# A change to a kernel

A Trainium2 kernel in Tile. Each change is traced through the code before it is run; then its result is given, and at the end why.

## The inputs

From the reference program:

~~~python
D_MODEL = 1024
BATCH = 1
SEQ = 256
DEPTH = 1
MOBA_HEADS = 8
MOBA_HEAD_DIM = 64
MOBA_BLOCK = 256
MOBA_TOPK = 3
MOBA_Q_CHUNK = 16
MOBA_WIDTH = MOBA_HEADS * MOBA_HEAD_DIM
DIFF_HEADS = 4
DIFF_HEAD_DIM = 64
DIFF_Q_BLOCK = 128
DIFF_WIDTH = DIFF_HEADS * 2 * DIFF_HEAD_DIM
N_BRANCHES = 2
IN_COLS = 3 * MOBA_WIDTH + 3 * DIFF_WIDTH + N_BRANCHES * D_MODEL
D_FF = -(-8 * D_MODEL // (3 * 256)) * 256
NORM_EPS = 1e-6
SUBLN_EPS = 1e-5
ALIBI_MAX_BIAS = 8.0
NEG = -1e30
kernel_name = 'hybrid_moba_diffattn_gated_sandwich_block'
_drawn_inputs = setup_inputs
def setup_inputs(seed: int = 0) -> dict:
    key = jax.random.key(seed)
    ks = jax.random.split(key, 17)
    L, D = DEPTH, D_MODEL
    def normal(k, shape, scale):
        return jax.random.normal(k, shape, dtype=jnp.float32) * scale
    def gain(k, n):
        return 1.0 + normal(k, (L, n), 0.05)
    return {
        'x': normal(ks[0], (BATCH, SEQ, D), 1.0),
        'norm_mix_pre_g': gain(ks[1], D),
        'w_in': normal(ks[2], (L, D, IN_COLS), D ** -0.5),
        'w_branch_a': normal(ks[3], (L, MOBA_WIDTH, D), MOBA_WIDTH ** -0.5),
        'w_branch_b': normal(ks[4], (L, DIFF_WIDTH, D), DIFF_WIDTH ** -0.5),
        'lam_q1': normal(ks[5], (L, DIFF_HEAD_DIM), 0.1),
        'lam_k1': normal(ks[6], (L, DIFF_HEAD_DIM), 0.1),
        'lam_q2': normal(ks[7], (L, DIFF_HEAD_DIM), 0.1),
        'lam_k2': normal(ks[8], (L, DIFF_HEAD_DIM), 0.1),
        'diff_subln_g': gain(ks[9], 2 * DIFF_HEAD_DIM),
        'w_out': normal(ks[10], (L, D, D), D ** -0.5),
        'norm_mix_post_g': gain(ks[11], D),
        'norm_ffn_pre_g': gain(ks[12], D),
        'w_gate': normal(ks[13], (L, D, D_FF), D ** -0.5),
        'w_up': normal(ks[14], (L, D, D_FF), D ** -0.5),
        'w_down': normal(ks[15], (L, D_FF, D), D_FF ** -0.5),
        'norm_ffn_post_g': gain(ks[16], D),
    }
def setup_inputs(seed=0):
    import zlib
    import numpy as np
    out = dict(_drawn_inputs(seed))
    spreads = {}
    factors = {}
    for name, (base, spread) in spreads.items():
        noise = np.random.default_rng([zlib.crc32(name.encode()), seed]).standard_normal(out[name].shape)
        drawn = base * np.exp(spread * noise) if base else spread * noise
        out[name] = __import__('jax').numpy.asarray(drawn.astype(out[name].dtype))
    for name, factor in factors.items():
        out[name] = (out[name] * factor).astype(out[name].dtype)
    return out
~~~

## The kernel

This version passes the check below. Parts that the changes do not touch are left out, as marked.

~~~python
import math
from contextlib import ExitStack
import numpy as np
import concourse.bass as bass
import concourse.tile as tile
from concourse import mybir
from concourse.masks import make_identity
from concourse._compat import with_exitstack
import concourse._compat as _compat
def _quiet(msg, *args, **kwargs):
    pass
_compat.warn_once_per_call_stack = _quiet
_compat.log.warn_once_per_call_stack = _quiet
F32 = mybir.dt.float32
F32R = mybir.dt.float32r
BF16 = mybir.dt.bfloat16
AF = mybir.ActivationFunctionType
OP = mybir.AluOpType
AX = mybir.AxisListType
P = 128
D = 1024
S = 256
NT = S // P
KT = D // P
HD = 64
NPAIR = 8
DFF = 2816
NFF = DFF // P
NORM_EPS = 1e-6
SUBLN_EPS = 1e-5
LAM_INIT = 0.8 - 0.6 * math.exp(-0.3 * 0)
MASK = -1e30
GROUPS = [2, 0, 1, 5, 3, 4, 6, 7, 8, 9]
AHEAD = 4
MAN = 14
RAMP = [1,1,1,1,1,1,1,2,2,2,2,2,3,3,4,4]
NST = 2
SMW = 12
MOBA = [25,31,36,42]
DIFF = [48,54,60,66]
RBW = 4
WB = 5
RB = 7
NWARM = 13
NAT = 4
UNITS = [("R", 4), ("W", 6), ("R", 10), ("W", 12), ("R", 16), ("W", 18)]
def _slopes():
    n = 12
    sl = [float(np.float32(2.0 ** (-8.0 * i / n))) for i in range(1, n + 1)]
    diff = [2, 5, 8, 11]
    moba = [i for i in range(n) if i not in diff]
    return [sl[i] for i in moba] + [sl[i] for i in diff]
@with_exitstack
def tile_hybrid_block(
# ... lines 55 to 68 left out
    norm_ffn_pre_g: bass.AP,
    w_gate: bass.AP,
    w_up: bass.AP,
    w_down: bass.AP,
    norm_ffn_post_g: bass.AP,
    out: bass.AP,
):
    nc = tc.nc
    PSUM = bass.MemoryType.PSUM
    ctx.enter_context(tc.manual_schedule(engines={mybir.EngineType.PE, mybir.EngineType.SP}))
    const = ctx.enter_context(tc.tile_pool(name="const", bufs=1))
    wpool = ctx.enter_context(tc.tile_pool(name="wpool", bufs=WB))
    work = ctx.enter_context(tc.tile_pool(name="work", bufs=2))
    psum = ctx.enter_context(tc.tile_pool(name="psum", bufs=1, space=PSUM))
    def page(i, name, dt=F32):
        return const.tile([P, 1024], dt, tag=f"g{i}", name=name)
    turn = []
    def ps(tag):
        if tag == "s":
            turn.append(tag)
            tag = "s" + "ab"[len(turn) % 2]
        return psum.tile([P, 512], F32, tag=tag, bufs={"acc": 4}.get(tag, 1), name=tag)
    gran, jobs, job_of, extra, place = {}, [], {}, [], {}
    raw_order, page_order, raw_home, free = [], [], [], []
    cur = dict(raw=0, page=0, job=0, extra=0)
    there = []
    def raw_of(views, a, home="raw", name=None, behind=None):
        return dict(views=views, a=a, uses=0, home=home, there=False, pair=(), more=(), name=name, behind=behind)
    def rows(w, r0, nr, c0, ncol):
        return w[0, r0:r0 + nr * P, c0:c0 + ncol].rearrange("(a p) c -> p a c", p=P)
    def raw1(w, r0, nr, c0, ncol):
        return raw_of([(slice(0, ncol), rows(w, r0, nr, c0, ncol))], nr)
    def touch(r):
        if not r["there"]:
            r["there"] = True
            (page_order if r["home"] == "page" else raw_order).append(r)
    def use(*rs):
        for r in rs:
            touch(r)
            r["uses"] += 1
    def release(*rs):
        for r in rs:
            r["uses"] -= 1
            if not r["uses"] and r["home"] == "page":
                free.append(r["page"])
        load_raws()
    def add_job(fn, keys=()):
        jobs.append(fn)
        for k in keys:
            job_of[k] = len(jobs)
    def load_raw(r):
        if r["home"] == "page":
            r["page"] = free.pop(0)
            t = page(r["page"], "wpage")
        else:
            t = wpool.tile([P, 1024], F32, tag="raw", name="wraw", bufs=RB)
            raw_home.append(r)
        r["flat"] = t
        r["tile"] = t.rearrange("p (a c) -> p a c", a=r["a"])
        cur[r["home"]] += 1
        there.append(r["name"])
    def load_raws():
        while cur["raw"] < len(raw_order) and (len(raw_home) < RB or not raw_home[-RB]["uses"]):
            load(raw_order[cur["raw"]])
        while cur["page"] < len(page_order) and free and page_order[cur["page"]]["behind"] in (None, *there):
            load(page_order[cur["page"]])
    def load(r):
        load_raw(r)
        for c, v in r["views"]:
            nc.sync.dma_start(r["tile"][:, :, c], v)
        for n in range(max(len(q["more"]) for q in r["pair"]) if r["pair"] else 0):
            for q in r["pair"]:
                nc.gpsimd.dma_start(q["tile"], q["more"][n], accum_op=OP.add)
    def granule(n):
        g = gran[n]
        if g["hi"] is None:
            if n in place:
                g["hi"], g["lo"] = place[n]()
            else:
                g["hi"] = wpool.tile([P, 1024], F32R, tag="hi", name="whi")
                g["lo"] = wpool.tile([P, 1024], F32R, tag="lo", name="wlo")
        return g
    HALF = [slice(0, 512), slice(512, 1024)]
    def split_part(n, c, copy=None):
        g = granule(n)
        src, hi, lo = [t[:, c] for t in (g["raw"]["flat"], g["hi"], g["lo"])]
        if copy is None:
            nc.scalar.activation(hi, src, AF.Copy)
        else:
            copy(hi, src)
        nc.vector.tensor_tensor(lo, src, hi.bitcast(F32), op=OP.subtract)
        release(g["raw"])
    def new_gran(n, r):
        gran[n] = dict(raw=r, a=r["a"], hi=None, lo=None)
    def job_split(n, r, halves=None):
        if n not in gran:
            new_gran(n, r)
        if halves is None:
            use(r)
            add_job(lambda: split_part(n, slice(0, 1024)), [(n, 0), (n, 1)])
        for h in halves or ():
            use(r)
            add_job(lambda h=h: split_part(n, HALF[h]), [(n, h)])
    def split_to(n):
        while cur["job"] < min(n, len(jobs)):
            cur["job"] += 1
            jobs[cur["job"] - 1]()
    def W(n):
        g = gran[n]
        return [t.rearrange("p (a c) -> p a c", a=g["a"]) for t in (g["hi"], g["lo"])]
    def mm3(dst, l, r, start, stop, **kw):
        (lh, ll), (rh, rl) = l, r
        nc.tensor.matmul(dst, lh, rh, start=start, stop=False, **kw)
        nc.tensor.matmul(dst, lh, rl, start=False, stop=False, **kw)
        nc.tensor.matmul(dst, ll, rh, start=False, stop=stop, **kw)
    def split(src, hi, lo, scale=None):
        if scale is None:
            nc.scalar.activation(hi, src, AF.Copy)
            nc.vector.tensor_tensor(lo, src, hi.bitcast(F32), op=OP.subtract)
        else:
            nc.scalar.activation(hi, src, AF.Copy, scale=scale)
            nc.vector.scalar_tensor_tensor(lo, src, scale, hi.bitcast(F32), op0=OP.mult, op1=OP.subtract)
    for g in GROUPS:
        for kc in range(4):
            job_split(("p", g, kc), raw1(w_in, kc * 2 * P, 2, g * 512, 512), (0, 1))
    mix_order = [("ab", 0), ("ab", 1), ("ab", 2), ("z", 0), ("ab", 3), ("z", 1), ("ab", 4), ("z", 2), ("ab", 5),
                 ("ab", 6), ("ab", 7), ("z", 3)]
    zr = [raw1(w_out, k * P, 1, 0, 1024) for k in range(KT)]
    for n, i in mix_order:
        if n == "z":
            job_split((n, i), zr[i])
        elif i % 2 == 0:
            for s, w in enumerate((w_branch_a, w_branch_b)):
                job_split((n, i // 2, s), raw1(w, 0, 4, i * P, 256))
    for h in range(2):
        for k in range(4, KT):
            job_split(("z", k), zr[k], (h,))
    nr = {(nm, kc): raw1(w, kc * 2 * P, 2, 0, NAT * P) for nm, w in (("gn", w_gate), ("un", w_up)) for kc in range(4)}
    for kc in range(2):
        new_gran(("gn", kc), nr["gn", kc])
        for j in range(2):
            use(nr["gn", kc])
            extra.append((("gn", kc), HALF[j]))
    for kc in range(2, 4):
        job_split(("gn", kc), nr["gn", kc], (0, 1))
    job_split(("un", 0), nr["un", 0], (0, 1))
    NTAIL = 4
    dr = [raw1(w_down, f * P, 1, 0, 1024) for f in range(NFF)]
    for f in range(NFF):
        dr[f]["name"] = ("d", f)
    wsum, sjobs = {}, []
    def job_add(dst, a, b):
        use(a, b)
        touch(dst)
        def f():
            nc.vector.tensor_tensor(dst["flat"], a["flat"], b["flat"], op=OP.add)
            release(a, b)
        add_job(f)
    def job_more(r):
        add_job(lambda: nc.gpsimd.dma_start(r["tile"], r["then"], accum_op=OP.add))
    def raws_of_W(f):
        def v(w, k0, i):
            return rows(w, (k0 + 2 * i) * P, 2, f * P, 512)
        def two(*wk, behind=None):
            p = [raw_of([(slice(0, 512), v(*wk[0], i))], 2, "page", behind=behind) for i in range(2)]
            for i in range(2):
                p[i]["more"] = [v(*x, i) for x in wk[1:]]
            p[1]["pair"] = p if wk[1:] else ()
            return p
        first = f == UNITS[1][1]
        b = {"11": two((w_gate, 0), behind=("d", 0) if first else None),
             "T1": two((w_gate, 0), (w_up, 0), behind=("d", 1) if first else None),
             "T3": two((w_up, 0), (w_up, 4), behind=("d", 1) if first else None),
             "22": two((w_up, 4), behind=("d", 3) if first else None), "21": two((w_gate, 4))}
        b["T2"] = b["T4"] = b["11"]
        for i in range(2):
            b["11"][i]["then"] = v(w_gate, 4, i)
        return b
    def units_before(i):
        k, f0 = UNITS[i]
        if i == 0:
            return list(range(NAT))
        kb, fb = UNITS[i - 1]
        return list(range(fb, fb + (4 if kb == "W" else 2)))
    sjobs = [raw_of([], 2, "page") for i in range(4)]
    def s_jobs(*ns):
        def f():
            if ns[0] == 0:
                use(*sjobs)
            for n in ns:
                add_job(lambda n=n: s_step(n))
        return [f]
    def plan_W(i):
        zs = [("z", f) for f in units_before(i)]
        if len(zs) == 2:
            return ["11", "T1", "T2", zs[0], "22", "T3"] + \
                (["21", zs[1], "T4"] if i < len(UNITS) - 1 else ["21", "T4", zs[1]])
        return ["11", "T1", "T2", zs[0], "22", zs[1], "T3", zs[2], "21"] + \
            ([zs[3], "T4"] if i < len(UNITS) - 1 else ["T4", zs[3]])
    for ui, (kind, f0) in enumerate(UNITS):
        if kind == "R":
            rr = [raw_of([(slice(0, 256), rows(w_gate, 2 * kc * P, 2, f0 * P, 256)),
                          (slice(256, 512), rows(w_up, 2 * kc * P, 2, f0 * P, 256))], 2) for kc in range(4)]
            todo = [lambda kc=kc: job_split(("r", f0, kc), rr[kc]) for kc in range(4)]
            if ui == 0:
                uns = [lambda kc=kc: job_split(("un", kc), nr["un", kc]) for kc in range(1, 4)]
                todo = uns[0:1] + s_jobs(0) + uns[1:2] + s_jobs(1) + uns[2:3] + s_jobs(2, 3, 4, 5) + todo[0:2] + \
                    s_jobs(6) + todo[2:3] + s_jobs(7, 8) + todo[3:4]
            todo += [lambda i=i: job_split(("d", i), dr[i]) for i in units_before(ui)]
        else:
            b, todo = raws_of_W(f0), []
            for n in ("11", "T1", "T3", "22", "21"):
                for r in b[n]:
                    touch(r)
            for n in plan_W(ui):
                if n[0] == "z":
                    todo.append(lambda f=n[1]: job_split(("d", f), dr[f]))
                    continue
                for i in range(2):
                    if n == "T1":
                        todo.append(lambda i=i: job_split(("T1", f0, i), b["T1"][i]))
                        todo.append(lambda i=i: job_add(b["T2"][i], b["11"][i], b["T3"][i]))
                    else:
                        todo.append(lambda n=n, i=i: job_split((n, f0, i), b[n][i]))
                    if n == "T2":
                        todo.append(lambda i=i: job_more(b["T2"][i]))
        for f in todo:
            f()
    for f in range(NFF - NTAIL, NFF):
        job_split(("d", f), dr[f])
    active = []
    def run(slots, ahead, starts={}):
        need = [max([job_of[h] for h in s["need"] if h in job_of], default=0) for s in slots]
        for i, s in enumerate(slots):
            split_to(max(need[:i + 1 + ahead(i)], default=0))
            for th in starts.get(i, []):
                active.append(th)
            s["pe"]()
            for f in s.get("post", []):
                f()
            for th in list(active) if not s.get("short") else ():
                try:
                    next(th)
                except StopIteration:
                    active.remove(th)
    def granules_ahead(slots, n, most, late):
        def f(i):
            j, seen = i + 1, set()
            while j < len(slots) and j - i <= most:
                seen |= {x for x, _ in slots[j]["need"]} - {x for x, _ in slots[i]["need"]}
                if len(seen) > n - (i >= len(slots) - late):
                    break
                j += 1
            return j - i - 1
        return f
    E = mybir.EngineType
    order = tc.manual_schedule(engines={E.Activation, E.DVE, E.Pool})
    order.__enter__()
    grow = const.tile([17, P], F32, tag="grow", name="grow")
    warm = const.tile([P, 2 * P], BF16, tag="warm", name="warm")
    nc.vector.memset(warm, 0.0)
    first = work.tile([P, 1], F32, tag="zs", name="first")
    nc.vector.memset(first, 0.0)
    nc.scalar.activation(first, first, AF.Copy)
    xt = const.tile([P, NT, D], F32, tag="xt", name="xt")
    def load_x(k0, n):
        cs = slice(k0 * P, (k0 + n) * P)
        nc.sync.dma_start(xt[:, :, cs], x[0, :, cs].rearrange("(t p) c -> p t c", p=P))
    def load_raw_parts(i):
        r = raw_order[i]
        load_raw(r)
        v = r["views"][0][1]
        return [lambda a=a: nc.sync.dma_start(r["tile"][:, a, :], v[:, a, :]) for a in range(r["a"])]
    nc.sync.dma_start(grow[0:8, :], norm_mix_pre_g.rearrange("o (k p) -> (o k) p", p=P))
    load_x(0, 1)
    parts = load_raw_parts(0)
    parts[0]()
    load_x(1, 1)
    parts[1]()
    load_x(2, 2)
    for f in load_raw_parts(1):
        f()
    load_x(4, 2)
    for f in load_raw_parts(2):
        f()
    load_x(6, 2)
    load_raws()
    ident = const.tile([P, P], F32, tag="ident", name="ident")
    make_identity(nc, ident)
    mhalf = const.tile([P, 1], F32, tag="mhalf", name="mhalf")
    nc.gpsimd.memset(mhalf, -0.5)
    ones = const.tile([P, P], F32, tag="ones", name="ones")
    nc.gpsimd.memset(ones, 1.0)
    def keep_warm(n, b=None):
        b = ps("t") if b is None else b
        for _ in range(n):
            nc.tensor.matmul(b[:, 0:2 * P], warm[:, 0:P], warm, start=True, stop=True)
    wb = ps("pv")
    keep_warm(NWARM, wb)
    gT = const.tile([P, 17], F32, tag="gT", name="gT")
    def gains(a, b):
        pg = ps("t")
        nc.tensor.transpose(pg[:, 0:b - a], grow[a:b, :], ident[a:b, a:b])
        nc.vector.tensor_copy(gT[:, a:b], pg[:, 0:b - a])
    def rstd(ms, n, eps, pool_tag, second=None):
        e = work.tile([P, 2], F32, tag="rs_e", name="rs_e", bufs=4)
        r = const.tile([P, 2], F32, tag=pool_tag, name=pool_tag) if pool_tag else \
            work.tile([P, 2], F32, tag="rs_r", name="rs_r", bufs=4)
        if second is None:
            nc.vector.tensor_scalar(e[:, 0:n], ms, eps, None, op0=OP.add)
        else:
            nc.vector.scalar_tensor_tensor(e[:, 0:n], ms, eps, second, op0=OP.add, op1=OP.add)
        nc.gpsimd.tensor_tensor(r[:, 0:n], e[:, 0:n], mhalf.to_broadcast([P, n]) if n > 1 else mhalf, op=OP.pow)
        return r
    def mean_sq(src, dst):
        scr = work.tile([P, D], BF16, tag="scr", name="scr", bufs=1)[:, 0:src.shape[1]]
        nc.scalar.activation(scr, src, AF.Square, scale=1.0 / math.sqrt(D), accum_out=dst)
    def row_bcast(r, dst):
        b = ps("t")
        for t in range(NT):
            dg = work.tile([P, P], F32, tag="dg", name="dg")
            nc.vector.tensor_scalar(dg, ident, r[:, t:t + 1], None, op0=OP.mult)
            nc.tensor.matmul(b[:, t * P:(t + 1) * P], ones, dg, start=True, stop=True)
        nc.vector.tensor_copy(dst, b[:, 0:S])
    hTh = const.tile([P, KT, S], F32R, tag="hTh", name="hTh")
    hTl = const.tile([P, KT, S], F32R, tag="hTl", name="hTl")
    def x_T(k):
        b = ps("s")
        for t in range(NT):
            nc.tensor.transpose(b[:, t * P:(t + 1) * P], xt[:, t, k * P:(k + 1) * P], ident)
        return b
    def x_split(k, b):
        split(b[:, 0:S], hTh[:, k, :], hTl[:, k, :], scale=gT[:, k:k + 1])
    gains(0, 8)
    b0 = x_T(0)
    keep_warm(3, wb)
    nc.scalar.activation(hTh[:, 0, :], b0[:, 0:S], AF.Copy, scale=gT[:, 0:1])
    split_part(("p", GROUPS[0], 0), HALF[0], copy=nc.vector.tensor_copy)
    cur["job"] = 1
    nc.vector.scalar_tensor_tensor(hTl[:, 0, :], b0[:, 0:S], gT[:, 0:1], hTh[:, 0, :].bitcast(F32), op0=OP.mult,
                                   op1=OP.subtract)
    def second():
        b1 = x_T(1)
        x_split(1, b1)
        split_to(2)
    def x_thread():
        nxt = x_T(2)
        for k in range(2, KT):
            b, nxt = nxt, x_T(k + 1) if k + 1 < KT else None
            x_split(k, b)
            yield
    ms1 = const.tile([P, 2, 2], F32, tag="ms1", name="ms1")
    R1 = const.tile([P, S], F32, tag="R1", name="R1")
    rs1 = []
    def norm_thread():
        for h in range(2):
            for t in range(NT):
                mean_sq(xt[:, t, h * 512:(h + 1) * 512], ms1[:, h, t:t + 1])
                yield
        rs1.append(rstd(ms1[:, 0, :], 2, NORM_EPS, "rs1", second=ms1[:, 1, :]))
        for _ in range(RBW):
            yield
        row_bcast(rs1[0], R1)
    slopes = _slopes()
    bias_ = [page(i, "bias").rearrange("p (h q) -> p h q", h=4) for i in range(3)]
    kt_ = [[page(3 + 2 * v + i, "kbd", F32R).rearrange("p (a m q) -> p a m q", a=2, m=2) for i in range(2)]
           for v in range(2)]
    kbd = [[kt_[v][p // 2][:, p % 2, :, :] for v in range(2)] for p in range(4)]
    def bias_thread():
# ... lines 438 to 440 left out
      nd = work.tile([P, S], F32, tag="fv", name="nd")
# ... lines 442 to 449 left out
    lam = const.tile([P, 2], F32, tag="lam", name="lam")[:, 0:1]
    def small_thread():
        lv = work.tile([P, 4, HD], F32, tag="fv", name="lv")
# ... lines 453 to 458 left out
        lp = work.tile([P, 2, HD], F32, tag="lp", name="lp", bufs=1)
        nc.vector.tensor_tensor(lp, lv[:, 0:2, :], lv[:, 2:4, :], op=OP.mult)
        lsum = work.tile([P, 2], F32, tag="rs_e", name="lsum", bufs=4)
        nc.vector.tensor_reduce(lsum, lp, axis=AX.X, op=OP.add)
        lexp = work.tile([P, 2], F32, tag="rs_r", name="lexp", bufs=4)
# ... lines 464 to 469 left out
    qT = {}
    vh, vl = [page(7 + v, "vhl", F32R).rearrange("p (t c) -> p t c", t=NT) for v in range(2)]
    dv = page(9, "dv").rearrange("p (t c) -> p t c", t=NT)
    gate_ = [page(10 + i, "gate").rearrange("p (c s q) -> p c s q", c=2, s=2) for i in range(4)]
    gate = [gate_[c // 2][:, c % 2, :, :] for c in range(KT)]
    def ev_q(base):
        def f(c, a):
            q = work.tile([P, S], F32, tag="qf", name="q", bufs=2)
            nc.vector.tensor_tensor(q, a, R1, op=OP.mult)
            qhl = work.tile([P, 2, S], F32R, tag="q", name="q", bufs=6)
            qT[base + c] = (qhl[:, 0, :], qhl[:, 1, :])
            split(q, *qT[base + c])
        return f
    def ev_k(c, a):
        kf = work.tile([P, S], F32, tag="qf", name="kf", bufs=2)
        nc.vector.tensor_tensor(kf, a, R1, op=OP.mult)
        for m in range(2):
            r = slice(m * HD, (m + 1) * HD)
            split(kf[r, :], *[k[r, m, :] for k in kbd[c]])
    def ev_mv(t, a):
        split(a, vh[:, t, :], vl[:, t, :], scale=rs1[0][:, t:t + 1])
    def ev_dv(t, a):
        nc.scalar.activation(dv[:, t, :], a, AF.Copy, scale=rs1[0][:, t:t + 1])
    def ev_gate(base, s):
        def f(c, a):
            nc.vector.tensor_tensor(gate[base + c][:, s, :], a, R1, op=OP.mult)
        return f
    def group_T(g, evac):
        acc, out_ = [], []
        def pe(kc, i):
            if kc == 0:
                acc.extend(ps("acc") for _ in range(2))
            w = W(("p", g, kc))
            for c, j in [(c, j) for c in (2 * i, 2 * i + 1) for j in range(2)]:
                k = kc * 2 + j
                mm3(acc[c][:, 0:S], [t[:, j, c * P:(c + 1) * P] for t in w],
                    (hTh[:, k, :], hTl[:, k, :]), start=k == 0, stop=k == KT - 1)
        for kc in range(4):
            for i in range(2):
                need = [(("p", g, kc), j) for j in range(2)]
                post = [lambda c=c: evac(c, acc[c][:, 0:S]) for c in (2 * i, 2 * i + 1)] if kc == 3 else []
                out_.append(dict(pe=lambda kc=kc, i=i: pe(kc, i), need=need, post=post))
        return out_
    late = []
    def group_N(g, evac, first=False):
        acc, out_ = [], []
        def pe(kc, i):
            if not acc:
                acc.extend(ps("acc") for _ in range(NT))
            by_k = first and kc < 3
            tj = [(t, i) for t in range(NT)] if by_k else [(i, j) for j in range(2)]
            for n in range(3):
                for t, j in tj:
# ... lines 523 to 525 left out
                    l, r = [(hTh, wh), (hTl, wh), (hTh, wl)][n]
                    nc.tensor.matmul(acc[t], l[:, k, ts_], r, start=k == 0 and n == 0,
                                     stop=k == KT - 1 and n == 2)
                if first and kc == i == n == 0:
                    second()
        for kc in range(4):
            for i in range(2):
                n = ("p", g, kc)
                need = [(n, i)] if first and kc < 3 else [(n, 0), (n, 1)]
                done = [i] if kc == 3 and not first else []
                post = [lambda t=t: evac(t, acc[t]) for t in done]
                out_.append(dict(pe=lambda kc=kc, i=i: pe(kc, i), need=need, post=post))
        if first:
            late.append(lambda: [evac(t, acc[t]) for t in range(NT)])
        return out_
    yh, yl = {}, {}
    for nm in "ab":
        yh[nm], yl[nm] = [page(14 + 2 * "ab".index(nm) + v, f"y{nm}", F32R).rearrange("p (k q) -> p k q", k=4)
                          for v in range(2)]
    def maps(p):
        sb, es, rcs = {}, {}, {}
        for t in (1, 0):
            n = P * (t + 1)
            sb[t] = ps("s")
            mm3(sb[t][:, 0:2 * n], [q[:, t * P:(t + 1) * P] for q in qT[p]], [k[:, :, 0:n] for k in kbd[p % 4]],
                start=True, stop=True)
        yield
        for t in (1, 0):
            yield
            n = P * (t + 1)
            e = work.tile([P, 2, S], F32, tag="e", name="e", bufs=4)
            nmx = work.tile([P, 2], F32, tag="nmx", name="nmx", bufs=4)
            sm = work.tile([P, 2], F32, tag="sm", name="sm", bufs=4)
            rc = work.tile([P, 2], F32, tag="rc", name="rc", bufs=4)
            for m in range(2):
                h = 2 * p + m if p < 4 else 8 + p - 4
                nc.vector.tensor_tensor_reduce(e[:, m, 0:n], sb[t][:, m * n:(m + 1) * n], bias_[h // 4][:, h % 4, S - n:S],
                                               op0=OP.add, op1=OP.min, scale=-0.125, scalar=3e38,
                                               accum_out=nmx[:, m:m + 1])
# ... lines 565 to 569 left out
    def moba(p):
# ... lines 571 to 580 left out
        for kt in range(NT):
            nq = NT - kt
            b = ps("t" if kt == 0 else "pv")[:, 0:2 * nq * P].rearrange("p (m q) -> p m q", m=2)
            for m in range(2):
                for t in range(kt, NT):
                    nc.tensor.transpose(b[:, m, (t - kt) * P:(t - kt + 1) * P], es[t][:, m, kt * P:(kt + 1) * P],
                                        ident)
            pt.append(b)
        pp = []
        for kt in range(NT):
            yield
            nq = NT - kt
            h = work.tile([P, 2, nq * P], F32R, tag=f"ph{kt}", name="ph", bufs=1)
            l = work.tile([P, 2, nq * P], F32R, tag=f"pl{kt}", name="pl", bufs=1)
            split(pt[kt], h, l)
            pp.append((h, l))
        yield
        yield
# ... lines 599 to 606 left out
    def diff(p):
# ... lines 608 to 625 left out
        aT = work.tile([P, 3 * P], F32, tag="ph0", name="aT", bufs=1)
# ... lines 627 to 633 left out
        ms = work.tile([P, 2], F32, tag="dms", name="dms", bufs=2)
        scr = work.tile([P, P], BF16, tag="scr", name="dscr", bufs=1)
# ... lines 636 to 641 left out
        yn = work.tile([P, S], F32, tag="pl0", name="yn", bufs=1)
# ... lines 643 to 650 left out
        split(b[:, 0:S], yh["b"][:, hd, :], yl["b"][:, hd, :], scale=gT[:, 16:17])
    slots = group_N(2, ev_mv, first=True) + group_T(0, ev_q(0)) + group_T(1, ev_k)
    slots[8]["post"] = late
    slots += group_N(5, ev_dv) + group_T(3, ev_q(4)) + group_T(4, ev_k)
    for s in range(2):
        for g in range(2):
            slots += group_T(6 + 2 * s + g, ev_gate(4 * g, s))
    starts = {0: [x_thread()], NST: [norm_thread()], 8: [bias_thread()], 7: [small_thread()]}
    for p in range(4):
        starts[MOBA[p]] = [moba(p)]
        starts[DIFF[p]] = [diff(4 + p)]
    run(slots[:MAN], lambda i: RAMP[i], starts)
    order.__exit__(None, None, None)
    run(slots[MAN:], lambda i: AHEAD, {i - MAN: v for i, v in starts.items()})
    while active:
        for th in list(active):
# ... lines 667 to 670 left out
    def post_gain(v):
        g = const.tile([P, D], F32, tag="gp", name="gp")
        nc.sync.dma_start(g, bass.AP(tensor=v.tensor, offset=v.offset, ap=[[0, P], [1, D]]))
        return g
    gp1 = post_gain(norm_mix_post_g)
    mT = [[page((0, 1, 2, 7)[2 * v + i], "mT", F32R).rearrange("p (k q) -> p k q", k=4) for v in range(2)]
          for i in range(2)]
    free.extend([8, 9])
    side = ["s", "s", "t", "pv"]
    def sig(c):
        nc.scalar.activation(gate[c], gate[c], AF.Sigmoid)
    def ab_slots(c):
        bank = []
        def pe(s):
            if s == 0:
                bank.append(ps(side[c % 4]))
            wh, wl = [v[:, :, (c % 2) * P:(c % 2 + 1) * P] for v in W(("ab", c // 2, s))]
            nm = "ab"[s]
            for k in range(4):
                mm3(bank[0][:, s * S:(s + 1) * S], (wh[:, k, :], wl[:, k, :]),
                    (yh[nm][:, k, :], yl[nm][:, k, :]), start=k == 0, stop=k == 3)
        def post():
            pr = work.tile([P, 2, S], F32, tag="e", name="pr", bufs=4)
            nc.vector.tensor_tensor(pr.rearrange("p a q -> p (a q)"), bank[0],
                                    gate[c].rearrange("p a q -> p (a q)"), op=OP.mult)
            mg = work.tile([P, S], F32, tag="mg", name="mg")
            nc.vector.tensor_tensor(mg, pr[:, 0, :], pr[:, 1, :], op=OP.add)
            split(mg, *[m[:, c % 4, :] for m in mT[c // 4]])
        return [dict(pe=lambda: pe(0), need=[(("ab", c // 2, 0), 0)], post=[lambda: sig(c + 1)] if c + 1 < KT else []),
                dict(pe=lambda: pe(1), need=[(("ab", c // 2, 1), 0)], post=[post])]
    def out_part(z, name, lhs, ks, t, hf, last, pieces=None):
        for k in ks:
            for c0, c1, bank in pieces or z[t]:
                if c0 // 512 == hf:
                    mm3(bank[:, 0:c1 - c0], lhs(k, t), [v[:, 0, c0:c1] for v in W((name, k))],
                        start=k == 0, stop=k == last)
    zb = []
    def z_slots(name, k, lhs, last):
        def pe(hf):
            if not zb:
                zb.extend([(0, 512, ps("acc")), (512, 1024, ps("acc"))] for _ in range(NT))
                if name == "d":
                    zb[1][1:] = [(512, 768, zb[1][1][2]), (768, 1024, ps("pv"))]
            for t in range(NT):
                out_part(zb, name, lhs, [k], t, hf, last)
        return [dict(pe=lambda h=h: pe(h), need=[((name, k), h)]) for h in range(2)]
    def z_tail(name, ks, lhs, t, last):
        if name == "d" and t == 1:
            return [dict(pe=lambda i=i: out_part(zb, name, lhs, ks[2 * i:2 * i + 2], t, 0, last),
                         need=[((name, k), 0) for k in ks[2 * i:2 * i + 2]]) for i in range(2)] + \
                   [dict(pe=lambda i=i: out_part(zb, name, lhs, ks, t, 1, last, [zb[t][1 + i]]),
                         need=[((name, k), 1) for k in ks]) for i in range(2)]
        return [dict(pe=lambda h=h, i=i: out_part(zb, name, lhs, ks[2 * i:2 * i + 2], t, h, last),
                     need=[((name, k), h) for k in ks[2 * i:2 * i + 2]]) for h in range(2) for i in range(2)]
    def m_of(k, t):
        return [m[:, k % 4, t * P:(t + 1) * P] for m in mT[k // 4]]
    zgs = []
    def in_pages(*i):
        return lambda: [page(j, "wextra", F32R) for j in i]
    def in_free():
        return [page(free.pop(0), "wextra", F32R) for i in range(2)]
    def z7():
        zgs.extend(page(i, "zg") for i in (5, 6))
        return [page(j, "wextra", F32R) for j in (3, 4)]
    place[("z", 7)] = z7
    place[("gn", 0)], place[("gn", 1)] = in_pages(10, 11), in_pages(12, 13)
    for f in range(NFF - NTAIL, NFF):
        place[("d", f)] = in_free
    sig(0)
    slots = []
    for n, i in mix_order:
        slots += ab_slots(i) if n == "ab" else z_slots("z", i, m_of, KT - 1)
    def post_norm(zt, gp, eps, zg):
        ms = work.tile([P, 4], F32, tag="pms", name="pms", bufs=2)
        n = len(zt)
        e = work.tile([P, 2], F32, tag="rs_e", name="rs_e", bufs=4)[:, 0:1]
        r = work.tile([P, 2], F32, tag="rs_r", name="rs_r", bufs=4)
        def piece(i):
            c0, c1, bank = zt[i]
            z = bank[:, 0:c1 - c0]
            scr = work.tile([P, 512], BF16, tag="scr", name="scr", bufs=1)
# ... lines 752 to 755 left out
            nc.vector.tensor_tensor(zg[:, c0:c1], z, gp[:, c0:c1], op=OP.mult)
            if i == n - 2 and i == 0:
                nc.vector.tensor_scalar(ms[:, 3:4], ms[:, 0:1], eps, None, op0=OP.add)
            elif i == n - 2:
                nc.vector.scalar_tensor_tensor(ms[:, 3:4], ms[:, 0:1], eps, ms[:, 1:2], op0=OP.add, op1=OP.add)
        return piece, r, zg
    h2h = const.tile([P, KT, S], F32R, tag="hTh", name="h2h")
    h2l = const.tile([P, KT, S], F32R, tag="hTl", name="h2l")
    ms2 = const.tile([P, 2], F32, tag="ms1", name="ms2")
    def add_x(xout, zg, r, xin, c0, c1):
        nc.vector.scalar_tensor_tensor(xout[:, c0:c1], zg[:, c0:c1], r[:, 0:1], xin[:, c0:c1], op0=OP.mult, op1=OP.add)
    def x2_T(t, k0, n):
        b = ps("t" if k0 % 4 == 0 else "pv")
        for k in range(k0, k0 + n):
            nc.tensor.transpose(b[:, (k - k0) * P:(k - k0 + 1) * P], xt[:, t, k * P:(k + 1) * P], ident)
        ts_ = slice(t * P, (t + 1) * P)
        for k in range(k0, k0 + n):
            nc.scalar.activation(h2h[:, k, ts_], b[:, (k - k0) * P:(k - k0 + 1) * P], AF.Copy, scale=gT[:, 8 + k:9 + k])
        for k in range(k0, k0 + n):
            nc.vector.scalar_tensor_tensor(h2l[:, k, ts_], b[:, (k - k0) * P:(k - k0 + 1) * P], gT[:, 8 + k:9 + k],
                                           h2h[:, k, ts_].bitcast(F32), op0=OP.mult, op1=OP.subtract)
    def split_extra():
        split_part(*extra[cur["extra"]])
        cur["extra"] += 1
# ... lines 780 to 782 left out
    def norm2(t):
        pn.append(post_norm(zb[t], gp1, NORM_EPS, zgs[t]))
        pn[t][0](0)
    def c0():
        pn[0][0](1)
        for c in range(0, D, 256):
            add_x(xt[:, 0, :], pn[0][2], pn[0][1], xt[:, 0, :], c, c + 256)
# ... lines 790 to 793 left out
    def split_next():
        split_to(cur["job"] + 1)
# ... lines 796 to 798 left out
    t1[3]["post"] = [lambda: pn[1][0](1)]
    run(slots + t0, lambda i: AHEAD if i < len(slots) else 8)
    order = tc.manual_schedule(engines={E.Activation, E.DVE, E.Pool})
    order.__enter__()
# ... lines 803 to 805 left out
    def x2(c):
        add_x(xt[:, 1, :], pn[1][2], pn[1][1], xt[:, 1, :], c * 256, (c + 1) * 256)
    def nat(bank, nm, t, ks):
        ts_ = slice(t * P, (t + 1) * P)
        for k in ks:
            mm3(bank, (h2h[:, k, ts_], h2l[:, k, ts_]), [v[:, k % 2, :] for v in W((nm, k // 2))],
                start=k == 0, stop=k == KT - 1)
# ... lines 813 to 836 left out
    eps3 = const.tile([P, 2], F32, tag="lam", name="eps3")
# ... lines 838 to 840 left out
    def f_of(f, t):
        return fT[f, t]
    def f_T(fvs, f0, n, tag):
        def pe():
# ... lines 845 to 849 left out
            h, l = [work.tile([P, 512], F32R, tag="q", name="fT", bufs=6) for _ in range(2)]
            for i, t, j in w:
                c = (i * n + j) * P
                fT[f0 + j, t] = [v[:, c:c + P] for v in (h, l)]
            nc.scalar.activation(h, b, AF.Copy)
            yield
            nc.vector.tensor_tensor(l, b, h.bitcast(F32), op=OP.subtract)
        def start():
            th = pe()
            next(th)
            active.append(th)
        return dict(pe=start, need=[], short=True)
    Sp = [page(14 + i, "S", F32R).rearrange("p (r k q) -> p r k q", r=2, k=4) for i in range(4)]
    def A(t, kh):
        return lambda k: [v[:, 4 * kh + k, t * P:(t + 1) * P] for v in (h2h, h2l)]
    def R_(r):
        return lambda k: [Sp[2 * v + r // 2][:, r % 2, k, :] for v in range(2)]
    def s_step(n):
        full = [r["flat"].rearrange("p (k q) -> p k q", k=4) for r in sjobs[0:2]]
        sf = [r["flat"].rearrange("p (r k q) -> p r k q", r=2, k=4) for r in sjobs[2:4]]
        a = [[full[kh][:, :, t * P:(t + 1) * P] for kh in range(2)] for t in range(NT)]
        r1, r2, r3, r4 = [sf[r // 2][:, r % 2, :, :] for r in range(4)]
        if n < 2:
            nc.vector.tensor_tensor(full[n], h2h[:, 4 * n:4 * n + 4, :].bitcast(F32),
                                    h2l[:, 4 * n:4 * n + 4, :].bitcast(F32), op=OP.add)
        elif n < 6:
            d, x, y, op = [(r1, a[1][0], a[1][1], OP.subtract), (r2, r1, a[0][0], OP.subtract),
                           (r3, a[0][0], a[1][0], OP.subtract), (r4, a[0][1], r2, OP.add)][n - 2]
            nc.vector.tensor_tensor(d, x, y, op=op)
        elif n < 8:
            split(sjobs[n - 4]["flat"], *[Sp[2 * v + n - 6].rearrange("p r k q -> p (r k q)") for v in range(2)])
        elif n == 8:
            release(*sjobs)
    def block(bank, a, n, f0, kp, start, stop):
        w = W((n, f0, kp))
        for j in range(2):
            k = 2 * kp + j
            mm3(bank, a(k), [v[:, j, :] for v in w], start=start and k == 0, stop=stop and k == 3,
                skip_group_check=True)
    def unit_W(ui, f0, ring):
        st, made = {}, {}
        banks = dict(zip("acb", ring))
        def bank(n):
            if n not in st:
                st[n] = ps(banks[n])
            return st[n]
        def slots_of(n, bk, a, start, post):
            return [dict(pe=lambda kp=kp: block(bank(bk), a, n, f0, kp, start, True), need=[((n, f0, kp), 0)],
                         post=[lambda: active.append(post())] if kp else []) for kp in range(2)]
        def copy(n, tag, bk, **kw):
            def f():
                made[n] = work.tile([P, 512], F32, tag=tag, name=n, **kw)
                nc.scalar.activation(made[n], st[bk], AF.Copy)
                yield
            return f
        def u1():
            nc.vector.tensor_tensor(made["v5"], made["v5"], st["a"], op=OP.subtract)
            yield
        def u0():
            u = made["s2"]
            nc.vector.tensor_tensor(u, st["c"], u, op=OP.subtract)
            yield
        def g0():
            g = made["s1"]
            nc.vector.tensor_tensor(g, st["b"], g, op=OP.add)
            yield
            nc.scalar.activation(g, g, AF.Silu, scale=rs2[:, 0:1])
            yield
            u = made["s2"]
            nc.vector.tensor_tensor(u, u, g, op=OP.mult)
        def g1():
            g = made["g1"] = work.tile([P, 512], F32, tag="e", name="g1", bufs=4)
            nc.scalar.activation(g, st["a"], AF.Silu, scale=rs2[:, 1:2])
            yield
            nc.vector.tensor_tensor(g, g, made["v5"], op=OP.mult)
        how = {"11": ("a", A(0, 0), True, copy("s1", "ph0", "a", bufs=1)),
               "T1": ("c", R_(0), True, copy("v5", "pl0", "c", bufs=1)),
               "T2": ("a", R_(1), False, copy("s2", "e", "a", bufs=4)), "22": ("c", R_(3), False, u0),
               "T3": ("a", R_(2), False, u1), "21": ("b", A(0, 1), True, g0), "T4": ("a", A(1, 1), False, g1)}
        sl = [s for n in plan_W(ui) for s in (z_slots("d", n[1], f_of, NFF - 1) if n[0] == "z" else slots_of(n, *how[n]))]
        return sl, [lambda tag: f_T({0: lambda: made["s2"]}, f0, 4, tag), lambda tag: f_T({1: lambda: made["g1"]}, f0, 4, tag)]
    def unit_R(f0, ring):
        st = []
        def pe(kc, t):
            if not st:
                st.extend(dict(b=ps(n)) for n in ring[0:2])
            w = W(("r", f0, kc))
            for j in range(2):
                k = 2 * kc + j
                mm3(st[t]["b"], [v[:, k, t * P:(t + 1) * P] for v in (h2h, h2l)], [v[:, j, :] for v in w],
                    start=k == 0, stop=k == KT - 1)
        def done(t):
            g = st[t]["f"] = work.tile([P, 512], F32, tag="e", name="fr", bufs=4)[:, 0:256]
            nc.scalar.activation(g, st[t]["b"][:, 0:256], AF.Silu, scale=rs2[:, t:t + 1])
            yield
            nc.vector.tensor_tensor(g, st[t]["b"][:, 256:512], g, op=OP.mult)
        sl = [dict(pe=lambda kc=kc, t=t: pe(kc, t), need=[(("r", f0, kc), 0)],
                   post=[lambda t=t: active.append(done(t))] if kc == 3 else []) for kc in range(4) for t in range(NT)]
        return sl, f_T({t: (lambda t=t: st[t]["f"]) for t in range(NT)}, f0, 2, ring[2])
    def nat_slots():
        def pe(kc, t):
            if not fu:
                fu.extend([ps("t"), ps("pv")])
            nat(fu[t], "un", t, (2 * kc, 2 * kc + 1))
        return [dict(pe=lambda kc=kc, t=t: pe(kc, t), need=[(("un", kc), 0), (("un", kc), 1)])
                for kc in range(4) for t in range(NT)]
    def nat_mul(t):
        nc.vector.tensor_tensor(fgs[t], fu[t], fgs[t], op=OP.mult)
    zb.clear()
    fgs = []
    def nat_silu(t):
        g = work.tile([P, NAT * P], F32, tag="e", name="fgs", bufs=4)
        nc.scalar.activation(g, fg[t], AF.Silu, scale=rs2[:, t:t + 1])
        fgs.append(g)
    slots = nat_slots()
    for t in range(NT):
        slots[t]["post"] = [lambda t=t: nat_silu(t)]
        slots[t - NT]["post"] = [lambda t=t: nat_mul(t)]
    left = [lambda _, t=t: f_T({t: lambda: fgs[t]}, 0, 4, "pv" if t else "t") for t in range(NT)]
    for i, (kind, f0) in enumerate(UNITS):
        ring = [("sa", "sb", "t")[(i + j) % 3] for j in range(3)]
        if kind == "R":
            zs = [s for f in units_before(i) for s in z_slots("d", f, f_of, NFF - 1)]
            sl, tr = unit_R(f0, ring)
            sl += zs[0:3] + [tr] + zs[3:]
            new = []
        else:
            sl, new = unit_W(i, f0, ring)
        if left:
            sl = sl[0:2] + [left[0](ring[2])] + sl[2:4] + [left[1](ring[2])] + sl[4:]
        slots += sl
        left = new
    tail = list(range(NFF - NTAIL, NFF))
    t0 = z_tail("d", tail, f_of, 0, NFF - 1)
    t1 = z_tail("d", tail, f_of, 1, NFF - 1)
    pn = []
    def norm3(t):
        pn.append(post_norm(zb[t], gp2, eps3[:, t:t + 1], zgs[t]))
        pn[t][0](0)
    def finish(t):
        piece, r, zg = pn[t]
        piece(len(zb[t]) - 1)
        for c0, c1 in ((0, 384), (384, 768), (768, 1024)):
            add_x(zg, zg, r, xt[:, t, :], c0, c1)
            nc.sync.dma_start(out[0, t * P:(t + 1) * P, c0:c1], zg[:, c0:c1])
    t0[1]["post"] = [lambda: norm3(0)]
    t0[3]["post"] = [lambda: finish(0)]
    t1[1]["post"] = [lambda: norm3(1)]
    t1[2]["post"] = [lambda: pn[1][0](1)]
    t1[3]["post"] = [lambda: finish(1)]
    ring = [("sa", "sb", "t")[(len(UNITS) + j) % 3] for j in range(3)]
    slots[-1:] = [left[0](ring[2])] + slots[-1:]
    slots += t0[0:1] + [left[1](ring[2])] + t0[1:] + t1
    run(slots, granules_ahead(slots, WB - 1, 6, 16))
    order.__exit__(None, None, None)
_INS = ['x', 'norm_mix_pre_g', 'w_in', 'w_branch_a', 'w_branch_b', 'lam_q1', 'lam_k1', 'lam_q2', 'lam_k2',
        'diff_subln_g', 'w_out', 'norm_mix_post_g', 'norm_ffn_pre_g', 'w_gate', 'w_up', 'w_down',
        'norm_ffn_post_g']
def kernel(**inputs):
    import concourse.bacc as _bacc
    from concourse.bass_utils import run_bass_kernel_spmd as _run
    nc = _bacc.Bacc("TRN2", target_bir_lowering=False, num_devices=1)
    arrays, args = {}, []
    for name in _INS:
        a = np.ascontiguousarray(inputs[name])
        arrays[f"in_{name}_dram"] = a
        args.append(nc.dram_tensor(f"in_{name}_dram", a.shape, mybir.dt.from_np(a.dtype), kind="ExternalInput").ap())
    args.append(nc.dram_tensor("out_0_dram", (1, S, D), F32, kind="ExternalOutput").ap())
    with tile.TileContext(nc) as tc:
        tile_hybrid_block(tc, *args)
    r = _run(nc, [arrays], core_ids=[0])
    return r.results[0]["out_0_dram"]
~~~

## The check

Each version is built for the chip and then run in the instruction-level simulator with its race detector on. The run must end, and the outputs must be finite and agree with the reference within bounds. A version can fail by a data race, a semaphore race, a deadlock, NaN or inf, wrong values, a read of memory that it has not written, or a refusal by the build. The simulator fills memory that was never written with NaN and refuses most reads of bytes that still belong to an earlier tile. Tile gives a tile its slot at its first write; tiles of one tag take their slots in the order in which the code first writes them, while other ready work may be reordered; a deadlock over slots is found when the kernel is built. The race detector takes semaphore waits and drains, with what follows from them, as order. Queue order serves between TensorE's matmuls and transposes, except in the row-tile case below; on another engine it does not order a compute instruction's write after an earlier compute instruction's read, whatever the distance. It also counts as data races, when nothing orders them, two engines on one PSUM bank and 32-partition quadrant, reads included; two matmuls from different row tiles of one tiling mode into one bank and quadrant; and two Pool instructions in which different Q7 cores both read or both write the same 16 partitions, the cores being counted from each operand's start partition. A wait on an engine's compute instruction covers its earlier compute instructions. Most reads of SBUF or PSUM bytes last written under another tensor's name are refused, padding included.

## Change 1, to the kernel above

~~~diff
--- before.py
+++ after.py
@@ -236,10 +236,14 @@
             p[1]["pair"] = p if wk[1:] else ()
             return p
         first = f == UNITS[1][1]
-        b = {"11": two((w_gate, 0), behind=("d", 0) if first else None),
-             "T1": two((w_gate, 0), (w_up, 0), behind=("d", 1) if first else None),
-             "T3": two((w_up, 0), (w_up, 4), behind=("d", 1) if first else None),
-             "22": two((w_up, 4), behind=("d", 3) if first else None), "21": two((w_gate, 4))}
+        if first:
+            b = {"11": two((w_gate, 0), behind=("d", 1)), "12": two((w_up, 0), behind=("d", 1)),
+                 "T1": [raw_of([], 2, "page") for i in range(2)], "22": two((w_up, 4), behind=("d", 3)),
+                 "21": two((w_gate, 4))}
+            b["T3"] = b["12"]
+        else:
+            b = {"11": two((w_gate, 0)), "T1": two((w_gate, 0), (w_up, 0)), "T3": two((w_up, 0), (w_up, 4)),
+                 "22": two((w_up, 4)), "21": two((w_gate, 4))}
         b["T2"] = b["T4"] = b["11"]
         for i in range(2):
             b["11"][i]["then"] = v(w_gate, 4, i)
@@ -260,11 +264,9 @@
         return [f]
     def plan_W(i):
         zs = [("z", f) for f in units_before(i)]
-        if len(zs) == 2:
-            return ["11", "T1", "T2", zs[0], "22", "T3"] + \
-                (["21", zs[1], "T4"] if i < len(UNITS) - 1 else ["21", "T4", zs[1]])
-        return ["11", "T1", "T2", zs[0], "22", zs[1], "T3", zs[2], "21"] + \
-            ([zs[3], "T4"] if i < len(UNITS) - 1 else ["T4", zs[3]])
+        if i == len(UNITS) - 1:
+            return ["11", "T1", "T2", *zs[:-1], "22", "21", "T3", zs[-1], "T4"]
+        return ["11", "T1", "T2", *zs[0:-1:2], "22", *zs[1:-1:2], "T3", "21", zs[-1], "T4"]
     for ui, (kind, f0) in enumerate(UNITS):
         if kind == "R":
             rr = [raw_of([(slice(0, 256), rows(w_gate, 2 * kc * P, 2, f0 * P, 256)),
@@ -274,9 +276,15 @@
                 uns = [lambda kc=kc: job_split(("un", kc), nr["un", kc]) for kc in range(1, 4)]
                 todo = uns[0:1] + s_jobs(0) + uns[1:2] + s_jobs(1) + uns[2:3] + s_jobs(2, 3, 4, 5) + todo[0:2] + \
                     s_jobs(6) + todo[2:3] + s_jobs(7, 8) + todo[3:4]
-            todo += [lambda i=i: job_split(("d", i), dr[i]) for i in units_before(ui)]
+            ds = [lambda i=i: job_split(("d", i), dr[i]) for i in units_before(ui)]
+            if ui == 0:
+                first = raws_of_W(UNITS[1][1])
+                add1 = [lambda i=i: job_add(first["T1"][i], first["11"][i], first["12"][i]) for i in range(2)]
+                ds[2:3] += add1[0:1]
+                ds += add1[1:2]
+            todo += ds
         else:
-            b, todo = raws_of_W(f0), []
+            b, todo = raws_of_W(f0) if ui > 1 else first, []
             for n in ("11", "T1", "T3", "22", "21"):
                 for r in b[n]:
                     touch(r)
@@ -290,8 +298,12 @@
                         todo.append(lambda i=i: job_add(b["T2"][i], b["11"][i], b["T3"][i]))
                     else:
                         todo.append(lambda n=n, i=i: job_split((n, f0, i), b[n][i]))
-                    if n == "T2":
+                    if n == "11" and ui == 1:
+                        todo.append(lambda i=i: job_add(b["T3"][i], b["12"][i], b["22"][i]))
+                    if n == "T2" and ui == len(UNITS) - 1:
                         todo.append(lambda i=i: job_more(b["T2"][i]))
+                    if n == "21" and ui < len(UNITS) - 1:
+                        todo.append(lambda i=i: job_add(b["T4"][i], b["T2"][i], b["21"][i]))
         for f in todo:
             f()
     for f in range(NFF - NTAIL, NFF):
@@ -998,7 +1010,7 @@
     t1[2]["post"] = [lambda: pn[1][0](1)]
     t1[3]["post"] = [lambda: finish(1)]
     ring = [("sa", "sb", "t")[(len(UNITS) + j) % 3] for j in range(3)]
-    slots[-1:] = [left[0](ring[2])] + slots[-1:]
+    slots[-2:] = [left[0](ring[2])] + slots[-2:]
     slots += t0[0:1] + [left[1](ring[2])] + t0[1:] + t1
     run(slots, granules_ahead(slots, WB - 1, 6, 16))
     order.__exit__(None, None, None)
~~~

### Trace

1. The hunks, in diff order.
   - `raws_of_W`: unit 1 (f0=6) gets pages 11, 12, 22 and 21 as plain loads, an empty T1 page, and `b["T3"] = b["12"]`. Its `behind` names become d1, d1, d3. Other units keep their loads.
   - `plan_W`: the order of products for split jobs and slots. Tags hi/lo; PSUM banks a, b, c of the ring.
   - Unit 0's `todo`: two `job_add` calls for T1 among the d0..d3 splits. DVE, page tiles.
   - `b, todo = raws_of_W(f0) if ui > 1 else first, []`: reuses the unit 1 pages.
   - The W planning loop: a T3 add in unit 1, `job_more` only in unit 5, a T4 add in units 1 and 3.
   - Tail: `slots[-2:] = [left[0](ring[2])] + slots[-2:]`, one slot earlier. PSUM tag `ring[2]`.

2. Names in hunk 1. `first` inside `raws_of_W` is local to it. The outer `first` is bound in the ui=0 pass and read at ui=1; the lambdas run in `for f in todo: f()`, ahead of `first = work.tile(...)`. No clash. T1 pages have no views, so `load` issues no DMA; `max(...) if r["pair"] else 0` gives 0. Their bytes come from the add `nc.vector.tensor_tensor(dst["flat"], a["flat"], b["flat"], op=OP.add)`, which writes all 1024 columns before the T1 split reads them.

3. Values in unit 1. Call the quarters g0, u0, u4, g4. `ds[2:3] += add1[0:1]` then `ds += add1[1:2]` gives d0, d1, d2, add T1[0], d3, add T1[1]. So T1 = g0+u0 is formed while 12 still holds u0. After each split of 11 comes T3 = 12+22 = u0+u4, in place in 12. After each T1 split comes T2 = 11+T3 = g0+u0+u4. Product 22 splits u4, which the T3 add only reads. After 21 is split, T4 = T2+21 = g0+u0+u4+g4, the sum that the accumulating DMA gave before. In place, dst and a coincide exactly, both SBUF fp32 on VectorE. Values hold; unit 3 likewise, with its T1 and T3 still summed by DMA.

4. Is any page used before `load_raw` gives it `flat`? The order after the four `sjobs` is 11[0], 12[0], T1[0], 11[1], 12[1], T1[1], 22[0], 22[1], 21[0], 21[1]. d1 comes seven raws after un2, and d3 seven after rr0; both have been split by the time the adds come up, so the `behind` tests are satisfied. `release(*sjobs)` is queued before rr3's split. The end of the kernel takes eight pages through `in_free`, so at least eight circulate (some of the lines that free them are left out). The T3 adds need the eighth; if only eight circulate, T1's splits then free pages for 21. No lookup fails on this count.

5. Use counts: each `job_add` calls `use(a, b)` while planning, and every `release` follows its emitted instruction. Page 11[i] is used by the T1 add, split 11, T2 add, split T2, T4 add and split T4; only the last frees it. A new tile on that page therefore never precedes an old reader in the code. Unit 5 keeps `job_more` after T2's split, and T4 after it. These accesses close under the tile dependencies.

6. `plan_W` by hand. Units 1 and 3 both have two z entries: `zs[0:-1:2]` is [z0], `zs[1:-1:2]` is []. The list is 11, T1, T2, z0, 22, T3, 21, z1, T4, which equals the old list. Unit 5 becomes 11, T1, T2, z16, 22, 21, T3, z17, T4; before, it ended 22, T3, 21, T4, z17. Jobs and slots both iterate `plan_W`, so the granules are split in the order in which PE consumes them, with the window of four ahead.

7. Threads in unit 5. `g0` starts at 21's second slot: add; then silu at T3's first slot; then `u*g` into `s2` at T3's second. `u0` ran at 22, so `s2` is right. `u1` runs at T3's second slot and reads bank a before T4 adds to it. All of `s2` has been emitted before z17. Reading `made["s2"]` earlier, before T4, is therefore sound as data.

8. Banks of unit 5. `ring = [("sa", "sb", "t")[(i + j) % 3] for j in range(3)]` with i=5 gives indices 2, 0, 1: "t", "sa", "sb". `banks = dict(zip("acb", ring))` makes a = "t", c = "sa", b = "sb". Bank a holds 11, then T2, T3 and T4, all in the one tile `st["a"]`, because `bank(n)` calls `ps` only when `n not in st`. T4 is `("a", A(1, 1), False, g1)`: it continues that accumulation, and `g1` then reads it with `nc.scalar.activation(g, st["a"], AF.Silu, ...)`.

9. The tail insertion. `ring` is recomputed with len(UNITS)=6: j=2 gives (6+2)%3 = 2, so `ring[2]` is "t". Is "t" idle where `left[0]("t")` now stands? In the old order the last slots were T4 kp0, T4 kp1, z17 h0, z17 h1, and `slots[-1:]` put the transposes between the two z17 slots: after T4 and after `g1`'s silu, the last access of bank a. In the new order the last two slots are T4 kp0 and T4 kp1, so `slots[-2:]` puts the transposes directly before T4. Bank a is not idle there: two matmul slots and a ScalarE read of it are still to come.

10. What follows. `f_T`'s opening lines are left out, but it takes `tag` and the printed `nc.scalar.activation(h, b, AF.Copy)` drains a bank b; `tag` is its only bank argument. `ps("t")` gives `bufs=1`, since only "acc" has more. The new "t" tile gets its slot at its first write, the PE transpose, and that must wait for the release of `st["a"]`, which depends on every accessor, T4's matmuls and `g1` included. PE is under `tc.manual_schedule`, so T4's matmuls stand behind the transposes in PE order. The transpose waits for T4, and T4 waits for the transpose to issue. Nothing can reorder the pair. The other seven banks do not help: four acc, pv, sa and sb are different tags.

11. Does the older use show the same cycle? Unit 3's ring is "sa", "sb", "t", a = "sa", and its `left` goes into unit 4 with ring[2] = "sa", at position 2 of the next unit's slots, after unit 3's T4. Reusing the a bank is the design, and it needs T4 first. `left[1]("t")` goes after `t0[0:1]`, behind `left[0]`, and adds no further cycle.

12. Weighing: the page arithmetic, use counts and product order hold, with only page availability resting partly on unseen lines. The moved `left[0]` asks for bank "t" while unit 5's T4 still has to write and `g1` still has to read it. That is a circular wait over a one-slot PSUM tag on every schedule, met when the kernel is built, before any value could be compared. The forecast is a deadlock.

Verdict before the run: it deadlocks (chance of passing: 4 in 100).

### Result

The version deadlocked.

~~~text
DeadlockException: Deadlock detected!
Tile t_4077 (needed by I-4078, InstMatmult from kernel.py::861) is waiting for a slot of tag 't' (without tag= or offset=, a tile's tag is its name) of pool 'psum' (bufs=1); all of that tag's slots are held by t_3915.
If the tiles on a line above must be live at the same time, raise bufs= for their tag or give some of them another tag.
  line 1030, in kernel: with tile.TileContext(nc) as tc:
~~~

## Trying a fix

Step 10 found this: t_4077 is the tile of `left[0]` with tag 't', and t_3915 is unit 5's `st["a"]`, still owed T4 and `g1`. A repair must name a drained bank; `ring[0]`, "sa", is finished after `u0`, and the earlier position stays.

~~~diff
--- before.py
+++ after.py
@@ -1011,5 +1011,5 @@
     t1[3]["post"] = [lambda: finish(1)]
     ring = [("sa", "sb", "t")[(len(UNITS) + j) % 3] for j in range(3)]
-    slots[-2:] = [left[0](ring[2])] + slots[-2:]
+    slots[-2:] = [left[0](ring[0])] + slots[-2:]
     slots += t0[0:1] + [left[1](ring[2])] + t0[1:] + t1
     run(slots, granules_ahead(slots, WB - 1, 6, 16))
~~~

Bank "sa" is last read by `u0` at product 22, so the transposes wait only for earlier work. `left[1]` takes "t" after T4 and `g1`'s silu; `g1`'s multiply is emitted at `t0[0]`, just before it, and `left[0]`'s low part at T4's first slot. The old message came at the closing schedule, so tracing finished. The remaining risk is a hidden slot wait or race in the reordered page sums, which looks small. Chance of passing: 88 in 100.

The patched version passed the check.

The pass confirms that the transposes can stand before T4 once they take "sa", and that the page sums and the new product order hold in the check; the patched version was not run on a chip, and no run tested one hunk alone. The patch cures the fault and gives up no part of the change: only the tag changes, and the position stays. `ring[1]`, "sb", would likely serve too, since `g0`'s add reads that bank at product 21's second slot.

## Why change 1 failed

A tile of a one-slot tag gets its slot only when the holder's last accessor has finished, and under `tc.manual_schedule` PE cannot pass a waiting instruction. A tile's first write on PE must therefore stand after the holder's last matmul in the code, and no reader of the holder may stand in its own engine's order behind work that needs the new tile. The one slot comes from `ps`, which gives `bufs=1` to every tag but "acc".

Before the change the same recomputed `ring` was safe: the old `plan_W` ended unit 5 with T4 and then z17, and `slots[-1:]` put the transposes between the two z17 slots, with T4 and `g1`'s silu already emitted.

On a chip. The build stops while the instructions are being ordered, so no program exists and nothing reaches a chip.

The trace in hindsight. The decisive steps are 8 to 10, and they hold.

One step has a loose count. Step 6 says "with the window of four ahead": `granules_ahead(slots, WB - 1, 6, 16)` allows four granules, but three in the last 16 slots, which begin at unit 5's T3. Nothing in the finding depends on it.

Step 4 rested partly on left-out lines about freed pages, and step 10 on `f_T`'s unseen opening. The message bears out step 10's reading of `f_T`: a matmul is what waits for a slot of tag 't'. The pass of the patched version settles the page doubt, the quarter sums and the new product order of steps 3 to 6 for the simulator. The trace named no second fault, and none showed.

To carry over. When a change moves the first write of a tile earlier in a manually ordered stream, work out which live tile holds the slot of its tag, here from the ring index. Check that the holder's accesses on that engine stand before the new position, and that none on another engine waits behind work that needs the new tile.
